# A change to a kernel

A Trainium2 kernel in raw Bass. Each change is traced through the code before it is run; then its result is given, and at the end why.

## The inputs

From the reference program:

~~~python
D_MODEL = 1024
BATCH = 1
SEQ = 1024
DEPTH = 1
DEC_BATCH = 8
DEC_SEQ = 1
PAST_LEN = 8192
PAGE_SIZE = 128
HEAD_DIM = 64
DSA_GROUPS = ((128, 1), (512, 4), (2048, 16))
DSA_HG = 4
DSA_NG = len(DSA_GROUPS)
DSA_HEADS = DSA_HG * DSA_NG
DSA_OUT = DSA_HG * HEAD_DIM
MLA_HEADS = 8
MLA_NOPE = 64
MLA_ROPE = 32
MLA_V = 64
MLA_Q_LORA = 384
MLA_KV_LORA = 256
MLA_ROW = MLA_KV_LORA + MLA_ROPE
MLA_OUT = MLA_HEADS * MLA_V
MLA_SCALE = (MLA_NOPE + MLA_ROPE) ** -0.5
ROPE_THETA = 10000.0
MEM_TOKENS = 256
MEM_HEADS = 4
MEM_HEAD_DIM = 64
MEM_WIDTH = MEM_HEADS * MEM_HEAD_DIM
D_FF = 4 * D_MODEL
REL_BUCKETS = 32
REL_MAX_DIST = 2048
EPS = 1e-6
Q_BLOCK = 128
IN_SIZES = (DSA_HEADS * HEAD_DIM,) * 3 + (MLA_Q_LORA, MLA_KV_LORA, MLA_ROPE, D_MODEL, D_MODEL)
IN_WIDTH = sum(IN_SIZES)
kernel_name = 'hybrid_dilated_mla_memory_decoder_step'
~~~

The reference program's inputs, by name, type and shape:

~~~text
x_prompt: float32 [1, 1024, 1024]
x_sample: float32 [8, 1, 1024]
mem_prompt: float32 [1, 256, 1024]
cache_dsa_w128: float32 [1, 8, 128, 2, 4, 64]
cache_dsa_w512: float32 [1, 8, 512, 2, 4, 64]
cache_dsa_w2048: float32 [1, 8, 2048, 2, 4, 64]
cache_mla: float32 [1, 640, 128, 288]
cache_mem_kv: float32 [1, 8, 256, 2, 4, 64]
page_table: int32 [8, 64]
rel_bias: float32 [32, 12]
g_mix: float32 [1, 1024]
w_in: float32 [1, 1024, 5024]
g_q: float32 [1, 384]
w_uq: float32 [1, 384, 768]
g_kv: float32 [1, 256]
w_uk: float32 [1, 256, 8, 64]
w_uv: float32 [1, 256, 8, 64]
w_pa: float32 [1, 256, 1024]
w_pb: float32 [1, 512, 1024]
w_o: float32 [1, 1024, 1024]
g_cross: float32 [1, 1024]
g_mem: float32 [1, 1024]
w_cq: float32 [1, 1024, 256]
w_ckv: float32 [1, 1024, 512]
w_co: float32 [1, 256, 1024]
g_mlp: float32 [1, 1024]
w_up: float32 [1, 1024, 4096]
w_down: float32 [1, 4096, 1024]
g_final: float32 [1024]
~~~

## The kernel

This version passes the check below. Parts that the changes do not touch are left out, as marked.

~~~python
from contextlib import ExitStack
import numpy as np
import concourse.bass as bass
from concourse import mybir
F32 = mybir.dt.float32
F32R = mybir.dt.float32r
I32 = mybir.dt.int32
ALU = mybir.AluOpType
ACT = mybir.ActivationFunctionType
AX_X = mybir.AxisListType.X
AX_XY = mybir.AxisListType.XY
P = 128
D = 1024
KD = D // P
SEQ = 1024
NB = 8
T = SEQ + NB
# ... lines 18 to 27 left out
TAPS = 128
GW = HG * HD
DSA_W = NG * GW
VROW = 3 * P - 1
# ... lines 32 to 34 left out
H = 8
NOPE, ROPE, VD = 64, 32, 64
QL, KL = 384, 256
ROW = KL + ROPE
MLA_SCALE = (NOPE + ROPE) ** -0.5
PAST, PAGE = 8192, 128
NPAGES = PAST // PAGE
UNIT = 16
UPB = NPAGES // UNIT
NU = NB * UPB
RG = UNIT // 4
SQ = 32
JG = 2
JN = UNIT // JG
CB = ROW // SQ
CG = 3
AS = 4
PARTS = UPB * 4
# ... lines 53 to 55 left out
MT = MEM // P
# ... lines 57 to 61 left out
QKV_CH = OFF_CQ // P
LAT_CH = (QL + KL) // P
C_ID, C_SWAP, C_CAUSAL, C_HM, C_E = 0, P, 2 * P, 3 * P, 3 * P + 8
C_FLIP = C_E + 8
C_W = C_FLIP + P
def sub(a, *dims):
    return bass.AP(tensor=a.tensor, offset=a.offset, ap=[list(a.ap[0])] + [list(d) for d in dims])
class Carve:
    def __init__(self, tensor, width):
        self.tensor, self.width, self.at = tensor, width, 0
# ... lines 72 to 82 left out
class Link:
    def __init__(self, eng, sem):
        self.eng, self.sem, self.n = eng, sem, 0
    def __call__(self, ins):
        self.n += 1
        ins.then_inc(self.sem, 1)
        self.eng.wait_ge(self.sem, self.n)
# ... lines 90 to 96 left out
def at(i, n=1):
# ... lines 98 to 111 left out
def stage_dsa(nc, ins, outs, dsa, upper, top, sem, sb, ps, mats, ones, qkvT, oaT, obT, rel_scr, rec_scr, s_out,
              n_out, ident_n):
    units = class_tiles()
    NUN = len(units)
    ident = mats[:, C_ID:C_ID + P]
# ... lines 117 to 126 left out
    HB = NB // 2
# ... lines 128 to 136 left out
        def _(pe):
            for c in range(QKV_CH):
                last = nc.tensor.transpose(ps[0:NB, 2 + c // 4, (c % 4) * P:(c % 4 + 1) * P],
                                           qkvT[:, c, SEQ:T], ident)
            last.then_inc(s_turned, 1)
        @block.gpsimd
        def _(pool):
            nc.gpsimd.memset(q_two[:].bitcast(F32), 0.0).then_inc(s_parts, 1)
            nc.gpsimd.tensor_tensor(pick_b[:], mats[0:LO + NB, C_ID:C_ID + NB], mats[0:LO + NB, C_ID + LO:C_ID + LO + NB],
                                    ALU.add).then_inc(s_parts, 1)
        @block.vector
        def _(dve):
            dve.wait_ge(s_turned, 1)
            flat = ps[0:NB, 2:7, :].rearrange("p b n -> p (b n)")
            nc.vector.tensor_copy(skv[:].rearrange("p a n -> p (a n)"), flat[:, 0:3 * DSA_W]).then_inc(s_copied, 1)
            dve.wait_ge(s_parts, 2)
            nc.vector.tensor_copy(q_two[0:NB, :], flat[:, 0:DSA_W]).then_inc(s_parts, 1)
            dve.wait_ge(s_parts, 3)
            nc.vector.tensor_tensor(q_two[LO:LO + NB, :], flat[:, 0:DSA_W], q_two[0:NB, :].bitcast(F32), ALU.subtract)
        @block.sync
        def _(sp):
            for f in range(2):
                load_taps(sp, f, 0)
            sp.wait_ge(s_copied, 1)
            for g, (w, _d) in enumerate(GROUPS):
                for which in range(2):
                    sp.dma_start(outs[f"s_dsa_w{w}"][0, :, w - 1, which].rearrange("b h d -> b (h d)"),
                                 skv[:, 1 + which, g * GW:(g + 1) * GW]).then_inc(s_kept, 16)
    with ExitStack() as st:
        NK = 4
        ROWS = NB * HG
        prod = sb(st, "s_prod", [P, NG, GW])
# ... lines 169 to 171 left out
        stat = sb(st, "s_stat", [ROWS, 4])
# ... lines 173 to 180 left out
        q_spread, q_used, own, tapped = sem("s_q_spread"), sem("s_q_used"), sem("s_own"), sem("s_tapped")
# ... lines 182 to 187 left out
            def _(sp):
                for b in range(NB):
                    a = rel_scr[0:1, P - 1:P]
                    src = bass.AP(tensor=a.tensor, offset=a.offset, ap=[[VROW, HG], [HG * VROW, NG], [1, TAPS + 1]])
                    sp.dma_start(sbias[b * HG:(b + 1) * HG], src).then_inc(bias_in, 16)
                for f in range(2):
                    sp.wait_ge(k_used, (f + 1) * HB)
                    load_taps(sp, f, 1)
                sp.wait_ge(s_kept, 16 * 2 * NG)
            @block.gpsimd
            def _(pool):
                nc.gpsimd.memset(pd[:], 0.0).then_inc(cleared, 1)
# ... lines 200 to 250 left out
            def _(act):
                act.wait_ge(maxed, 1)
                nc.scalar.activation(sfull[:].rearrange("p g n -> p (g n)"), sfull[:].rearrange("p g n -> p (g n)"),
                                     ACT.Exp, bias=stat[:, 1:2], accum_out=stat[:, 2:3]).then_inc(s_exp, 1)
# ... lines 255 to 318 left out
        return bass.AP(tensor=a.tensor, offset=a.offset, ap=[[1, P], [VROW, HG], [1, n]])
    with ExitStack() as st:
        kst = sb(st, "kst", [P, 2, GW])
        turned, copied, k_copied = sem("kv_turned"), sem("kv_copied"), sem("k_copied_out")
# ... lines 323 to 359 left out
            def _(act):
                for u in range(NUN):
                    act.wait_ge(turned, u + 1)
                    nc.scalar.activation(vtok[:, u, :], ps[:, u % 2, 256:512], ACT.Copy).then_inc(copied, 1)
                for g in range(2):
                    act.wait_ge(flipped, 2 * g + 2)
                    nc.scalar.activation(tab01[:, g].rearrange("p h n -> p (h n)"),
                                         ps[:, 2 + 2 * g:4 + 2 * g, :].rearrange("p a n -> p (a n)"), ACT.Copy)
                act.wait_ge(flipped, 5)
                nc.scalar.activation(tab2[:].rearrange("p h n -> p (h n)"), ps[:, 6, :], ACT.Copy)
            @block.vector
            def _(dve):
                for n, u in enumerate(kunits):
                    dve.wait_ge(turned, u + 1)
                    if n >= 2:
                        dve.wait_ge(k_stored[n % 2], n // 2 * 16)
                    nc.vector.tensor_copy(kst[:, n % 2, :], ps[:, 6 + n % 2, 0:GW]).then_inc(k_copied, 1)
# ... lines 377 to 393 left out
    rec = sb(outer, "dsa_rec", [P, NUN, 2 * HG])
# ... lines 395 to 398 left out
        scored, biased, own = sem("dsa_scored"), sem("dsa_biased"), sem("dsa_own")
        maxed, probs, turned = sem("dsa_maxed"), sem("dsa_probs"), sem("dsa_turned")
# ... lines 401 to 403 left out
            def _(sp):
                for u, (g, i, q, _prev, d) in enumerate(units):
                    sp.wait_ge(probs, u + 1)
                    if g == 0:
                        dst = rec_scr[i * P:(i + 1) * P, g, :]
                    elif g == 1:
                        dst = rec_scr[:, g, :].rearrange("(n r) f -> r n f", r=d)[i // 2, (i % 2) * P:(i % 2 + 1) * P]
                    else:
                        dst = rec_scr[:, g, :].rearrange("(n r) f -> r n f", r=d // 2)[i]
                    sp.dma_start(dst, rec[:, u, :]).then_inc(rec_out, 16)
# ... lines 414 to 523 left out
def stage_mla(nc, ins, outs, top, sem, sb, ps, mats, ones, gq, gkv, latT, lat, obT, part_scr, s_copy, end_phase,
              s_out, n_out,
              ident_n, eps, oaT, rec_scr, merge, qkvT, dsa, upper, row_of, sub_row):
    ident = mats[:, C_ID:C_ID + P]
    o_of, arena, rt, outer, rec_out, n_rec = merge
    low = Carve(qkvT[:].rearrange("p c t -> p (c t)"), QKV_CH * T)
    wuv = low([P, 2, H * VD])
    srow = low([NB, ROW])
    qs = low([P, 2, NB, 32])
    BH = NB * H
    rnew = low([BH, ROW])
    part = latT[:].rearrange("p c t -> p (c t)")[0:BH, 0:PARTS * (KL + 2)].rearrange("p (n f) -> p n f", n=PARTS)
    tab_in, sub_made, sub_masked = sem("page_tab_in"), sem("page_sub_made"), sem("page_sub_masked")
    lat_flat = latT[:].rearrange("p c t -> p (c t)")
    qq = lat_flat[:, (LAT_CH + 1) * T - CB * NB * 32:].rearrange("p (k b h) -> p k b h", k=CB, b=NB)
    first_rows = low([P, UNIT * ROW])
    above_first = low.at
# ... lines 541 to 549 left out
    sq = take([P, 3, T])
# ... lines 551 to 560 left out
    wl = small[:, 0:96].rearrange("p (t g h) -> p t g h", t=QT, g=NG)
# ... lines 562 to 568 left out
    own = sem("mla_own")
    squared, added, sums, rooted, inverted = (sem("lat_squared"), sem("lat_added"), sem("lat_sums"), sem("lat_rooted"),
                                              sem("lat_inverted"))
# ... lines 572 to 575 left out
    shifted, weighed, ready = sem("mrg_shifted"), sem("mrg_weighed"), sem("mrg_ready")
# ... lines 577 to 587 left out
    with nc.Block() as block, nc.allow_non_contiguous_dma(reason="weights as they lie"):
# ... lines 589 to 739 left out
        def _(pool):
            nc.gpsimd.memset(qs[:], 0.0).then_inc(qs_zeroed, 1)
            n = 0
            for r, (f, g) in enumerate(rounds):
                if g:
                    pool.wait_ge(scaled, r + 1)
                    if n:
                        pool.wait_ge(w_added, n)
                    o = oaT[:, :, f * HC:(f + 1) * HC]
                    nc.gpsimd.tensor_tensor(o, o, o_of[g][:, :, f * HC:(f + 1) * HC], ALU.add).then_inc(w_added, 1)
                    n += 1
# ... lines 751 to 841 left out
        stat = sb(st, "mla_stat", [P, 4, 4])
        k_made, k_copied = sem("k_made"), sem("k_copied")
        qh_set, q0_set, kr_set, pool_own = sem("qh_set"), sem("q0_set"), sem("kr_set"), sem("mla_pool_own")
        scored, own, maxed, probs = sem("mla_scored"), sem("mla_own2"), sem("mla_maxed"), sem("mla_probs")
        inverted = sem("mla_inverted")
        turned = [sem("mla_turned_lo"), sem("mla_turned_hi")]
# ... lines 848 to 1056 left out
    with ExitStack() as st:
        low.at = above_first
# ... lines 1059 to 1064 left out
        acc = sb(st, "smla_acc", [P, AS, KL + 2])
        negm = sb(st, "smla_negm", [P, 2])
        q_now = sb(st, "q_now", [P, 2, CB, 32])
        landed = [sem(f"pages_in{v}") for v in range(UPB)]
        turned, used = ([sem(f"smla_{x}{k}") for k in range(CG)] for x in ("rt_turned", "rt_used"))
        q_set = sem("q_set")
        pe_at = [sem("smla_pe_at_scores"), sem("smla_pe_at_probs")]
        maxed, probs, own = sem("smla_maxed"), sem("smla_probs"), sem("smla_own")
        p_turned, p_copied, valued, acced = (sem("smla_p_turned"), sem("smla_p_copied"), sem("smla_valued"),
                                             sem("smla_acced"))
        stored = [sem(f"part_out{a}") for a in range(AS)]
        def rows_in(eng, b, v):
            if v:
                eng.wait_ge(landed[v], (b + 1) * 16)
            elif isinstance(b, int) and b == 0:
                eng.wait_ge(first_in, 16)
            else:
                eng.wait_ge(landed[0], b * 16)
        part_in, rnew_in = sem("part_in"), sem("rnew_in")
# ... lines 1084 to 1103 stand in the diff
                    if u >= UPB:
                        pool.wait_ge(valued, u - (UPB - 1))
                    pool.indirect_dma_start(
                        rows[u % UPB][:].rearrange("p n f -> p (n f)"), None, cache_rows,
                        bass.IndirectOffsetOnAxis(ap=row_of[:, u:u + 1], axis=0)).then_inc(landed[u % UPB], 16)
            @block.tensor
            def _(pe):
                def score(u, s, lo, hi):
# ... lines 1112 to 1114 left out
                    for k in range(lo, hi):
                        pe.wait_ge(turned[k], u + 1)
# ... lines 1117 to 1197 left out
            def _(dve):
                def turn(u, k):
# ... lines 1200 to 1203 left out
                    nc.vector.transpose(rt[:, k * n:(k + 1) * n],
                                        rows[v][:, :, k * n * SQ:(k + 1) * n * SQ].rearrange("p n (c f) -> p c n f", c=n)
                                        ).then_inc(turned[k], 1)
                def row_max(u):
# ... lines 1208 to 1210 left out
                    nc.vector.tensor_reduce(acc[half[s], u % AS, KL:KL + 1], ps[half[s], 0:4, 0:JN * SQ], AX_XY, ALU.max).then_inc(own, 1)
                    dve.wait_ge(own, u + 1)
                    nc.vector.tensor_scalar(negm[half[s], s:s + 1], acc[half[s], u % AS, KL:KL + 1], -MLA_SCALE, None,
                                            ALU.mult).then_inc(maxed, 1)
                for a in range(AS):
                    nc.vector.memset(acc[half[1 - a % 2], a, KL:KL + 2], 0.0)
                for k in range(CG):
                    turn(0, k)
                for u in range(NU):
                    if u + 1 < NU:
                        for k in range(CG - 1):
                            turn(u + 1, k)
# ... lines 1223 to 1316 stand in the diff
        xnl = sb(up, "mlp_xn_lo", [P, KD, T], F32R)
    y_all = sb(st, "y", [P, KD, T])
    y = y_all[:].rearrange("p c t -> p (c t)")[:, 0:QT * D].rearrange("p (s d) -> p s d", s=QT)
    ssum, rstd = obT[:, 2], obT[:, 3]
# ... lines 1321 to 1323 left out
    wl = sb(st, "mlp_w_lo", [P, 2, KD, P], F32R)
    raw = oaT.rearrange("p c t -> p (c t)")[:, 0:2 * D].rearrange("p (s k n) -> p s k n", s=2, k=KD)
    sq = obT[:, 0:2, :]
# ... lines 1327 to 1330 left out
    h_squared, h_summed = sem("mlp_h_squared"), sem("mlp_h_summed")
    squared, u_hi, u_lo = sem("u_squared"), sem("mlp_u_hi"), sem("mlp_u_lo")
# ... lines 1333 to 1359 left out
        sp.dma_start(gb, bass.AP(tensor=g.tensor, offset=g.offset, ap=[[0, P], [1, D]])).then_inc(g_in, 16)
# ... lines 1361 to 1439 left out
        def step(i, last=False):
# ... lines 1441 to 1464 left out
    def vectors(dve):
# ... lines 1466 to 1498 left out
        def step(i, last=False):
# ... lines 1500 to 1522 left out
        for t in range(QT + 1):
            n = rows_of(t)
            if t in (0, QT // 2, QT):
# ... lines 1526 to 1528 left out
                nc.vector.reciprocal(f_stat[0:n, 1, cols], f_stat[0:n, 0, cols]).then_inc(f_inverted, 1)
# ... lines 1530 to 1533 left out
            nc.vector.scalar_tensor_tensor(
# ... lines 1535 to 1544 stand in the diff
        return ps[:, 3 * s:3 * s + 3, 0:TC]
    def pieces(a):
        return a.rearrange("p (a t) -> p a t", a=NT)
    with ExitStack() as mg:
# ... lines 1549 to 1553 left out
        with ExitStack() as st:
            wh = sb(st, "gate_w_hi", [P, 2, KD, P], F32R)
            wl = sb(st, "gate_w_lo", [P, 2, KD, P], F32R)
# ... lines 1557 to 1560 left out
            rstd_in, weighed = sem("rstd_in"), sem("gate_weighed")
# ... lines 1562 to 1569 left out
            with nc.Block() as block:
                @block.sync
                def _(sp):
                    def step(i):
                        for j, (off, w, kc) in enumerate(((OFF_GA, w_pa, 2), (OFF_GB, w_pb, 4))):
                            if not isinstance(i, int):
                                sp.wait_ge(prod, i * 2 + (j - 1))
                            sp.dma_start(wp[:, j, 0:kc], w[:, :, at(i * P, P)]).then_inc(w_in_p[j], 16)
                            at_least(sp, lo_made[j], i)
                            sp.dma_start(raw[:, j], w_in[:, :, at(i * P + off, P)]).then_inc(landed[j], 16)
                    step(0)
                    sp.dma_start(rstd[:], rstd_scr).then_inc(rstd_in, 16)
# ... lines 1582 to 1586 left out
                    sp.wait_ge(h_in, 16)
                @block.gpsimd
# ... lines 1589 to 1594 stand in the diff
                def _(pe):
                    def gate_product(i, j):
                        at_least(pe, lo_made[j], i + 1)
                        at_least(pe, weighed, i * 2 + j)
# ... lines 1599 to 1604 stand in the diff
                        at_least(pe, w_in_p[j], i * 16 + 16)
                        at_least(pe, prod_read, i * 2 + j)
                        src, kc = (oaT, 2) if j == 0 else (obT, 4)
                        for k in range(kc):
                            for t in range(NT):
                                last = nc.tensor.matmul(ps[:, 3 + t, 0:TC], wp[:, j, k, :],
                                                        src[:, k, t * TC:(t + 1) * TC], start=(k == 0),
                                                        stop=(k == kc - 1))
                        last.then_inc(prod, 1)
# ... lines 1614 to 1623 stand in the diff
                def _(act):
                    def upper(i, j):
                        at_least(act, landed[j], i * 16 + 16)
                        if j == 0:
                            at_least(act, gate, i * 2 - 1 if not isinstance(i, int) else 0)
# ... lines 1629 to 1631 left out
                    def sigmoid(j, m):
                        act.wait_ge(weighed, m)
# ... lines 1634 to 1640 stand in the diff
                    steps(act, KD, step)
                    sigmoid(1, 2 * KD)
                @block.vector
                def _(dve):
# ... lines 1645 to 1648 left out
                    def gated(i, j, m):
                        dve.wait_ge(gate, m)
                        at_least(dve, prod_read, m - 1)
                        nc.vector.tensor_tensor(pieces(sg[:, j]), banks(0), pieces(rstd[:]), ALU.mult
                                                ).then_inc(weighed, 1)
                        dve.wait_ge(gate_read, m)
                        dve.wait_ge(prod, m)
                        nc.vector.tensor_tensor(pieces(tmp[:, j]), pieces(sg[:, j]), banks(1),
                                                ALU.mult).then_inc(prod_read, 1)
                        if j == 1:
# ... lines 1659 to 1674 stand in the diff
            wh = sb(st, "wo_hi", [P, 2, KD, P], F32R)
            wl = sb(st, "wo_lo", [P, 2, KD, P], F32R)
            landed = wo_landed
            hi_made, lo_made, made, added = ([sem(f"wo_{x}{s}") for s in range(2)]
                                             for x in ("w_hi", "w_lo", "made", "added"))
            m_hi, m_lo, squared = sem("merged_hi"), sem("merged_lo"), sem("h_squared")
            summed = sem("h_summed")
            ssum, sq = oaT[:, 0], obT[:, 0:2]
            with nc.Block() as block:
                @block.sync
                def _(sp):
                    for c in range(2, KD):
                        s = c % 2
                        sp.wait_ge(lo_made[s], c // 2)
                        sp.dma_start(raw[:, s], w_o[:, :, c * P:(c + 1) * P]).then_inc(landed[s], 16)
# ... lines 1690 to 1723 left out
                def _(dve):
# ... lines 1725 to 1733 left out
                    def sums(c):
# ... lines 1735 to 1737 left out
                        nc.vector.tensor_tensor(h, h, banks(s), ALU.add).then_inc(added[s], 1)
                    for k in range(2):
                        merged(k)
                    for c in range(KD):
# ... lines 1742 to 1747 left out
                        if c == 0:
                            for k in range(2, KD):
                                merged(k)
                        else:
                            sums(c - 1)
                            if c >= 3:
                                add_square(c - 2)
# ... lines 1755 to 1760 stand in the diff
        qcT = sb(ca, "qcT", [P, 2, T])
        mkT = sb(ca, "mkT", [P, 2, MEM])
        mkv = sb(ca, "mkv", [P, MT, W2])
        with ExitStack() as st:
# ... lines 1765 to 1773 left out
            stat = sb(st, "mem_stat", [P, 3, MT])
            mem_in, w_in, own = sem("mem_in"), sem("cross_w_in"), sem("mem_own")
            wcq_in = [sem("wcq_in0"), sem("wcq_in1")]
            squared, turned, copied = sem("mem_squared"), sem("mem_turned"), sem("mem_copied")
# ... lines 1778 to 1783 left out
                def _(sp):
                    w_cq = ins["w_cq"][0].rearrange("(k p) n -> p k n", p=P)
                    sp.dma_start(wcq[:, :, 0:P], w_cq[:, :, 0:P]).then_inc(wcq_in[0], 16)
                    sp.dma_start(mem[:], ins["mem_prompt"][0].rearrange("(t p) d -> p t d", p=P)).then_inc(mem_in, 16)
                    sp.dma_start(wcq[:, :, P:GW], w_cq[:, :, P:GW]).then_inc(wcq_in[1], 16)
                    sp.dma_start(wkv[:], ins["w_ckv"][0].rearrange("(k p) n -> p k n", p=P)).then_inc(w_in, 16)
                    sp.wait_ge(kv_copied, MT)
                    sp.dma_start(outs["p_mem_kv"][0, 0].rearrange("(t p) a h d -> p t (a h d)", p=P), mkv[:]).then_inc(s_out, 16)
                    n_out[0] += 1
# ... lines 1793 to 1889 left out
        with ExitStack() as st:
            ROWS = NB * HG
            LO = 32
            HB = NB // 2
# ... lines 1894 to 1902 left out
            prod = sb(st, "cs_prod", [P, MT, GW])
# ... lines 1904 to 1908 left out
            scored, own, maxed, probs = sem("ca_scored"), sem("ca_own"), sem("ca_maxed"), sem("ca_probs")
            normed, turned, pt_a, pt_v = sem("ca_normed"), sem("ca_turned"), sem("ca_pt_a"), sem("ca_pt_v")
            summed, oc_hi, oc_lo = sem("ca_summed"), sem("ca_oc_hi"), sem("ca_oc_lo")
            q_turned, q_set, q_spread, q_used, s_set = (sem("cs_q_turned"), sem("cs_q_set"), sem("cs_q_spread"),
# ... lines 1913 to 1917 left out
            vs_copied, vs_turned = sem("cs_vs_copied"), sem("cs_vs_turned")
# ... lines 1919 to 1925 stand in the diff
            (mlp_feed, mlp_products, mlp_scalars, mlp_vectors, mlp_scale_x, mlp_upper_w, mlp_lower_x, mlp_lower_w) = stage_mlp(
                nc, ins, outs, sem, sb, mlp, ps, ones, eps, gains, oaT, obT, hT, xnh, product3, ident, banks, pieces,
                s_copy, s_out, n_out, added, h_summed)
            def sample_out(a, h):
                part = slice(HD * (h % 2), HD * (h % 2) + HD)
                return (a[part, h // 2, SEQ:T].rearrange("p (f j) -> p f j", f=2),
                        sub(ps[part, 7, (h // 2) * P + h:(h // 2) * P + h + 1], [2 * P, 2], [32, HB]))
            with nc.Block() as block:
                @block.sync
                def _(sp):
                    sp.dma_start(wco[:], ins["w_co"][0].rearrange("(k p) n -> p k n", p=P)).then_inc(wco_in, 16)
                    for b in range(NB):
                        sp.dma_start(kvt[:, b], ins["cache_mem_kv"][0, b].rearrange("(t p) a h d -> p t (a h d)", p=P)).then_inc(kv_in[b], 16)
                    mlp_feed(sp)
                @block.gpsimd
                def _(pool):
                    nc.gpsimd.memset(q_two[:].bitcast(F32), 0.0).then_inc(s_set, 1)
                    nc.gpsimd.tensor_tensor(pick_b[:], mats[0:LO + NB, C_ID:C_ID + NB], mats[0:LO + NB, C_ID + LO:C_ID + LO + NB],
                                            ALU.add).then_inc(s_set, 1)
                    nc.gpsimd.memset(ptk[:], 0.0).then_inc(s_set, 1)
                    for c in range(1, KD):
# ... lines 1947 to 1953 stand in the diff
                        if u >= 2:
                            pe.wait_ge(probs, u - 1)
                        for h in range(HG):
                            part = slice(HD * (h % 2), HD * (h % 2) + HD)
                            last = nc.tensor.matmul(ps[:, 2 * (u % 2) + h % 2, (h // 2) * MEM:(h // 2 + 1) * MEM],
                                                    qcT[part, h // 2, u * P:(u + 1) * P], mkT[part, h // 2, :],
# ... lines 1960 to 2049 left out
                def _(act):
# ... lines 2051 to 2061 left out
                    for u in range(QT + 1):
# ... lines 2063 to 2080 left out
                        if u == 7:
                            act.wait_ge(vs_turned, 1)
                            for h in range(HG):
                                out, src = sample_out(oh, h)
                                last = nc.scalar.activation(out, src, ACT.Copy)
# ... lines 2086 to 2094 stand in the diff
                @block.vector
                def _(dve):
                    link = Link(dve, own)
                    def front(u):
                        dve.wait_ge(scored, u + 1)
                        src = ps[:, 2 * (u % 2):2 * (u % 2) + 2, :].rearrange("p a (b n) -> p b a n", b=2)
# ... lines 2101 to 2188 left out
def build(nc, ins, outs):
    top = ExitStack()
    with top:
        phase_sems = []
        def sem(name):
            phase_sems.append(nc.alloc_semaphore(name=name))
            return phase_sems[-1]
        def end_phase():
            nc.clear_and_free_semaphores(list(phase_sems))
            phase_sems.clear()
            nc.all_engine_barrier()
        def sb(stack, name, shape, dt=F32):
            return stack.enter_context(nc.sbuf_tensor(name, shape, dt))
        def dram(name, shape):
            return nc.dram_tensor(name, shape, F32, kind="Internal").ap()
        ps = top.enter_context(nc.psum_tensor("ps", [P, 8, 512], F32))
        mats = sb(top, "mats", [P, C_W])
        ones = sb(top, "ones", [P, P])
        gains = sb(top, "gains", [P, 5, KD])
        gq = sb(top, "gq", [P, 3])
        gkv = sb(top, "gkv", [P, 2])
        eps = sb(top, "eps", [P, 1])
        xnh = sb(top, "xn_hi", [P, KD, T], F32R)
        ident = mats[:, C_ID:C_ID + P]
        x_scr = dram("x_scr", [P, KD, T])
        xnl_scr = dram("xnl_scr", [P, KD, T])
        rstd_scr = dram("rstd_scr", [P, T])
        rel_scr = dram("rel_scr", [NTAB * HG, VROW])
        rec_scr = dram("rec_scr", [SEQ, NG, 2 * HG])
        part_scr = dram("part_scr", [NU, P, KL + 2])
        s_copy = top.enter_context(nc.semaphore("s_copy"))
        s_out = top.enter_context(nc.semaphore("s_out"))
        n_out = [0]
        def ident_n(n):
            return mats[0:n, C_ID:C_ID + n]
# ... lines 2224 to 2229 left out
        def norm_stage(name, src, dst, gain, chunks, lo=0, hi=T, pieces=NT, loads=None):
# ... lines 2231 to 2242 left out
                        def _(sp):
                            loads(sp)
                    @block.scalar
                    def _(act):
                        for t in range(pieces):
                            nc.scalar.activation(dst[:, 0:chunks, cols[t]], src[:, 0:chunks, cols[t]],
                                                 ACT.Square).then_inc(squared, 1)
                        for t in range(pieces):
                            act.wait_ge(spread, t + 1)
                            nc.scalar.activation(root[:, t, :], ps[:, t, 0:width], ACT.Sqrt,
                                                 bias=eps[:, 0:1],
                                                 scale=1.0 / (chunks * P)).then_inc(rooted, 1)
                    @block.tensor
                    def _(pe):
                        for t in range(pieces):
                            pe.wait_ge(summed, t + 1)
                            nc.tensor.matmul(ps[:, t, 0:width], ones[:], ssum[:, t, :],
                                             start=True, stop=True).then_inc(spread, 1)
# ... lines 2261 to 2277 left out
        oaT = sb(top, "oaT", [P, 2, T])
        obT = sb(top, "obT", [P, 4, T])
        lat, dsa, upper, inp = ExitStack(), ExitStack(), ExitStack(), ExitStack()
        latT = sb(lat, "latT", [P, LAT_CH + 1, T])
# ... lines 2282 to 2285 left out
        hT, squares = qkvT[:, QKV_CH - KD:QKV_CH], qkvT[:, 0:QT + 1, 0:D]
# ... lines 2287 to 2303 left out
                def _(sp):
                    sp.dma_start(mats[:], ins["const_mats"]).then_inc(mats_in, 16)
                    for t in range(QT + 1):
                        n = P if t < QT else NB
                        src = ins["x_prompt"][0, t * P:(t + 1) * P, :] if t < QT else ins["x_sample"][:, 0, :]
                        if t >= XS:
                            sp.wait_ge(x_turned, t - XS + 1)
                            sp.wait_ge(squared, t - XS + 1)
                        sp.dma_start(xt[0:n, t % XS, :], src).then_inc(x_in[t % XS], 16)
# ... lines 2313 to 2385 left out
        with inp:
# ... lines 2387 to 2401 left out
            with nc.Block() as block, nc.allow_non_contiguous_dma(reason="narrow rope columns"):
# ... lines 2403 to 2460 left out
                def _(dve):
# ... lines 2462 to 2493 left out
                        drain(0, c // 2, out_of(c))
# ... lines 2495 to 2503 stand in the diff
        'cache_mem_kv', 'page_table', 'rel_bias', 'g_mix', 'w_in', 'g_q', 'w_uq', 'g_kv', 'w_uk', 'w_uv', 'w_pa',
        'w_pb', 'w_o', 'g_cross', 'g_mem', 'w_cq', 'w_ckv', 'w_co', 'g_mlp', 'w_up', 'w_down', 'g_final']
_OUTS = [('y_prompt', (1, SEQ, D)), ('y_sample', (NB, 1, D)),
         ('p_dsa_w128', (1, 1, 128, 2, HG, HD)), ('p_dsa_w512', (1, 1, 512, 2, HG, HD)),
         ('p_dsa_w2048', (1, 1, SEQ, 2, HG, HD)), ('p_mla_rows', (1, 1, SEQ, ROW)),
# ... lines 2509 to 2511 left out
def constants():
    f = np.float32
    mats = np.zeros((P, C_W), f)
# ... lines 2515 to 2547 left out
def kernel(**inputs):
# ... lines 2549 to 2551 left out
    arrays, ins, outs = {}, {}, {}
    for name, a in [(n, inputs[n]) for n in _INS] + list(constants().items()):
        a = np.ascontiguousarray(a)
        arrays[f"in_{name}"] = a
        ins[name] = nc.dram_tensor(f"in_{name}", a.shape, mybir.dt.from_np(a.dtype), kind="ExternalInput").ap()
    for name, shape in _OUTS:
        outs[name] = nc.dram_tensor(f"out_{name}", shape, F32, kind="ExternalOutput").ap()
# ... lines 2559 to 2561 left out
~~~

## The check

Each version is built for the chip and then run in the instruction-level simulator with its race detector on. The run must end, and the outputs must be finite and agree with the reference within bounds. A version can fail by a data race, a semaphore race, a deadlock, NaN or inf, wrong values, a read of memory that it has not written, or a refusal by the build. The simulator fills memory that was never written with NaN and refuses most reads of bytes that still belong to an earlier tile.

## Change 1, to the kernel above

~~~diff
--- before.py
+++ after.py
@@ -1084,20 +1084,27 @@
         with nc.Block() as block:
             @block.sync
             def _(sp):
-                for u in range(NU):
-                    sp.wait_ge(acced, u + 1)
-                    sp.dma_start(part_scr[u], acc[:, u % AS, :]).then_inc(stored[u % AS], 16)
+                def fetch(b):
+                    for a in range(AS):
+                        sp.wait_ge(stored[a], 16 * UPB // AS * (b + 1))
+                    src = part_scr[UPB * b, 0:1, 0:1]
+                    sp.dma_start(part[b * H:(b + 1) * H, 0:PARTS - 1],
+                                 bass.AP(tensor=src.tensor, offset=src.offset,
+                                         ap=[[KL + 2, H], [32 * (KL + 2), PARTS - 1], [1, KL + 2]])).then_inc(part_in, 16)
                 for b in range(NB):
                     r = outs["s_mla_rows"][0, b, 0:1, 0:1]
                     sp.dma_start(rnew[b * H:(b + 1) * H, :],
                                  bass.AP(tensor=r.tensor, offset=r.offset, ap=[[0, H], [1, ROW]])).then_inc(rnew_in, 16)
-                for a in range(AS):
-                    sp.wait_ge(stored[a], 16 * NU // AS)
-                for b in range(NB):
-                    a = part_scr[UPB * b, 0:1, 0:1]
-                    sp.dma_start(part[b * H:(b + 1) * H],
-                                 bass.AP(tensor=a.tensor, offset=a.offset,
-                                         ap=[[KL + 2, H], [32 * (KL + 2), PARTS], [1, KL + 2]])).then_inc(part_in, 16)
+                for u in range(NU):
+                    sp.wait_ge(acced, u + 1)
+                    sp.dma_start(part_scr[u], acc[:, u % AS, :]).then_inc(stored[u % AS], 16)
+                    if u >= UPB and u % UPB == 1:
+                        fetch(u // UPB - 1)
+                fetch(NB - 1)
+                src = part_scr[UPB - 1, P - 32:P - 31, 0:1]
+                sp.dma_start(part[:, PARTS - 1],
+                             bass.AP(tensor=src.tensor, offset=src.offset,
+                                     ap=[[UPB * P * (KL + 2), NB], [KL + 2, H], [1, KL + 2]])).then_inc(part_in, 16)
             @block.gpsimd
             def _(pool):
                 for u in range(1, NU):
@@ -1223,94 +1230,94 @@
                     row_max(u)
                     if u + 1 < NU:
                         turn(u + 1, CG - 1)
-    with ExitStack() as st:
-        qtok = sb(st, "qtok", [BH, ROW])
-        qsc = sb(st, "mm_qsc", [P, 3, BH])
-        prod = sb(st, "mm_prod", [BH, ROW])
-        m = sb(st, "mm_m", [BH, PARTS + 1])
-        w = sb(st, "mm_w", [BH, PARTS + 1])
-        wl = sb(st, "mm_wl", [BH, PARTS + 1])
-        stat = sb(st, "mm_stat", [BH, 4])
-        wn = sb(st, "mm_wn", [BH, PARTS + 1])
-        HALF = PARTS // 2
-        accm = sb(st, "mm_acc", [BH, KL])
-        diag = sb(st, "mm_diag", [BH, PARTS + 1 - HALF, BH])
-        added = sem("mm_added")
-        olS = sb(st, "olS", [P, 2, BH])
-        q_packed, q_turned, own = sem("q_packed"), sem("qtok_turned"), sem("mm_own")
-        shifted, weighed, done, turned = sem("mm_shifted"), sem("mm_weighed"), sem("mm_done"), sem("mm_turned")
-        copied, unlat = sem("mm_copied"), sem("mm_unlat")
-        with nc.Block() as block:
-            @block.tensor
-            def _(pe):
-                pe.wait_ge(q_packed, 1)
-                for c in range(2):
-                    nc.tensor.transpose(ps[0:BH, 0, c * P:(c + 1) * P], qsc[:, c, :], ident)
-                nc.tensor.transpose(ps[0:BH, 0, KL:ROW], qsc[0:ROPE, 2, :], ident_n(ROPE)).then_inc(q_turned, 1)
-                pe.wait_ge(done, 1)
-                for i in range(HALF, PARTS + 1):
-                    for c in range(2):
-                        rec = part[:, i, c * P:(c + 1) * P] if i < PARTS else rnew[:, c * P:(c + 1) * P]
-                        nc.tensor.matmul(ps[:, 1 + c, 0:BH], rec, diag[:, i - HALF, :], start=(i == HALF), stop=False)
-                pe.wait_ge(added, 1)
-                for c in range(2):
-                    last = nc.tensor.matmul(ps[:, 1 + c, 0:BH], accm[:, c * P:(c + 1) * P], ident_n(BH), start=False,
-                                            stop=True)
-                last.then_inc(turned, 1)
-                pe.wait_ge(copied, 1)
-                for h in range(H):
-                    for c in range(2):
-                        last = nc.tensor.matmul(ps[0:VD, 3, h * NB:(h + 1) * NB], wuv[:, c, h * VD:(h + 1) * VD],
-                                                sub(olS[:, c, h:h + 1], [H, NB]), start=(c == 0), stop=(c == 1))
-                last.then_inc(unlat, 1)
-            @block.scalar
-            def _(act):
-                act.wait_ge(shifted, 1)
-                nc.scalar.activation(w[:], m[:], ACT.Exp, bias=stat[:, 1:2], scale=MLA_SCALE).then_inc(weighed, 1)
-            @block.vector
-            def _(dve):
-                link = Link(dve, own)
-                for c in range(2):
-                    nc.vector.tensor_copy(qsc[:, c, :].rearrange("p (b h) -> p b h", b=NB), qs[:, c, :, 0:H])
-                nc.vector.tensor_copy(qsc[0:ROPE, 2, :].rearrange("p (b h) -> p b h", b=NB),
-                                      qq[0:ROPE, CB - 1, :, 0:H]).then_inc(q_packed, 1)
-                dve.wait_ge(q_turned, 1)
-                link(nc.vector.tensor_copy(qtok[:], ps[0:BH, 0, 0:ROW]))
-                dve.wait_ge(rnew_in, 16 * NB)
-                link(nc.vector.tensor_tensor(prod[:], qtok[:], rnew[:], ALU.mult))
-                link(nc.vector.tensor_reduce(m[:, PARTS:PARTS + 1], prod[:], AX_X, ALU.add))
-                dve.wait_ge(part_in, 16 * NB)
-                for s in range(2):
-                    for to in range(2):
-                        n, k = 4 * s + JG * s, 4 * s + JG * to
-                        last = nc.vector.tensor_copy(sub(m[:, k:k + 1], [8, UPB // 2], [1, JG]),
-                                                     sub(part[:, n, KL:KL + 1], [8 * (KL + 2), UPB // 2], [KL + 2, JG]))
+    low.at = above_first - UNIT * ROW
+    qtok = low([BH, ROW])
+    qsc = low([P, 3, BH])
+    prod = low([BH, ROW])
+    m = low([BH, PARTS + 1])
+    w = low([BH, PARTS + 1])
+    wl = low([BH, PARTS + 1])
+    stat = low([BH, 4])
+    wn = low([BH, PARTS + 1])
+    HALF = PARTS // 2
+    accm = low([BH, KL])
+    diag = low([BH, PARTS + 1 - HALF, BH])
+    olS = low([P, 2, BH])
+    added = sem("mm_added")
+    q_packed, q_turned, own = sem("q_packed"), sem("qtok_turned"), sem("mm_own")
+    shifted, weighed, done, turned = sem("mm_shifted"), sem("mm_weighed"), sem("mm_done"), sem("mm_turned")
+    copied, unlat, merged = sem("mm_copied"), sem("mm_unlat"), sem("mm_merged")
+    def pe_turn(pe):
+        pe.wait_ge(q_packed, 1)
+        for c in range(2):
+            nc.tensor.transpose(ps[0:BH, 6, c * P:(c + 1) * P], qsc[:, c, :], ident)
+        nc.tensor.transpose(ps[0:BH, 6, KL:ROW], qsc[0:ROPE, 2, :], ident_n(ROPE)).then_inc(q_turned, 1)
+    def pe_lat(pe):
+        pe.wait_ge(done, 1)
+        for i in range(HALF, PARTS + 1):
+            for c in range(2):
+                rec = part[:, i, c * P:(c + 1) * P] if i < PARTS else rnew[:, c * P:(c + 1) * P]
+                nc.tensor.matmul(ps[:, 6 + c, 0:BH], rec, diag[:, i - HALF, :], start=(i == HALF), stop=False)
+        pe.wait_ge(added, 1)
+        for c in range(2):
+            last = nc.tensor.matmul(ps[:, 6 + c, 0:BH], accm[:, c * P:(c + 1) * P], ident_n(BH), start=False, stop=True)
+        last.then_inc(turned, 1)
+    def pe_unlat(pe):
+        pe.wait_ge(copied, 1)
+        for h in range(H):
+            for c in range(2):
+                last = nc.tensor.matmul(ps[0:VD, 6, h * NB:(h + 1) * NB], wuv[:, c, h * VD:(h + 1) * VD],
+                                        sub(olS[:, c, h:h + 1], [H, NB]), start=(c == 0), stop=(c == 1))
+        last.then_inc(unlat, 1)
+    def act_weigh(act):
+        act.wait_ge(shifted, 1)
+        nc.scalar.activation(w[:], m[:], ACT.Exp, bias=stat[:, 1:2], scale=MLA_SCALE).then_inc(weighed, 1)
+    def dve_new(dve, link):
+        for c in range(2):
+            nc.vector.tensor_copy(qsc[:, c, :].rearrange("p (b h) -> p b h", b=NB), qs[:, c, :, 0:H])
+        nc.vector.tensor_copy(qsc[0:ROPE, 2, :].rearrange("p (b h) -> p b h", b=NB),
+                              qq[0:ROPE, CB - 1, :, 0:H]).then_inc(q_packed, 1)
+        dve.wait_ge(q_turned, 1)
+        link(nc.vector.tensor_copy(qtok[:], ps[0:BH, 6, 0:ROW]))
+        dve.wait_ge(rnew_in, 16 * NB)
+        link(nc.vector.tensor_tensor(prod[:], qtok[:], rnew[:], ALU.mult))
+        link(nc.vector.tensor_reduce(m[:, PARTS:PARTS + 1], prod[:], AX_X, ALU.add))
+    def dve_weigh(dve, link):
+        dve.wait_ge(part_in, 16 * (NB + 1))
+        for s in range(2):
+            for to in range(2):
+                n, k = 4 * s + JG * s, 4 * s + JG * to
+                last = nc.vector.tensor_copy(sub(m[:, k:k + 1], [8, UPB // 2], [1, JG]),
+                                             sub(part[:, n, KL:KL + 1], [8 * (KL + 2), UPB // 2], [KL + 2, JG]))
+        link(last)
+        link(nc.vector.tensor_reduce(stat[:, 0:1], m[:], AX_X, ALU.max))
+        nc.vector.tensor_scalar(stat[:, 1:2], stat[:, 0:1], -MLA_SCALE, None, ALU.mult).then_inc(shifted, 1)
+        dve.wait_ge(weighed, 1)
+        nc.vector.tensor_tensor(wl[:, 0:PARTS], w[:, 0:PARTS], part[:, :, KL + 1], ALU.mult)
+        link(nc.vector.tensor_copy(wl[:, PARTS:PARTS + 1], w[:, PARTS:PARTS + 1]))
+        link(nc.vector.tensor_reduce(stat[:, 2:3], wl[:], AX_X, ALU.add))
+        link(nc.vector.reciprocal(stat[:, 3:4], stat[:, 2:3]))
+        link(nc.vector.tensor_scalar(wn[:], w[:], stat[:, 3:4], None, ALU.mult))
+        nc.vector.tensor_tensor(diag[:], sub(mats[0:BH, C_ID:C_ID + 1], [0, PARTS + 1 - HALF], [1, BH]),
+                                sub(wn[:, HALF:HALF + 1], [1, PARTS + 1 - HALF], [0, BH]), ALU.mult).then_inc(done, 1)
+    def dve_sum(dve, link):
+        link(nc.vector.tensor_scalar(accm[:], part[:, 0, 0:KL], wn[:, 0:1], None, ALU.mult))
+        for i in range(1, HALF):
+            last = nc.vector.scalar_tensor_tensor(out=accm[:], in0=part[:, i, 0:KL], scalar=wn[:, i:i + 1],
+                                                  in1=accm[:], op0=ALU.mult, op1=ALU.add)
+            if i < HALF - 1:
                 link(last)
-                link(nc.vector.tensor_reduce(stat[:, 0:1], m[:], AX_X, ALU.max))
-                nc.vector.tensor_scalar(stat[:, 1:2], stat[:, 0:1], -MLA_SCALE, None, ALU.mult).then_inc(shifted, 1)
-                dve.wait_ge(weighed, 1)
-                nc.vector.tensor_tensor(wl[:, 0:PARTS], w[:, 0:PARTS], part[:, :, KL + 1], ALU.mult)
-                link(nc.vector.tensor_copy(wl[:, PARTS:PARTS + 1], w[:, PARTS:PARTS + 1]))
-                link(nc.vector.tensor_reduce(stat[:, 2:3], wl[:], AX_X, ALU.add))
-                link(nc.vector.reciprocal(stat[:, 3:4], stat[:, 2:3]))
-                link(nc.vector.tensor_scalar(wn[:], w[:], stat[:, 3:4], None, ALU.mult))
-                nc.vector.tensor_tensor(diag[:], sub(mats[0:BH, C_ID:C_ID + 1], [0, PARTS + 1 - HALF], [1, BH]),
-                                        sub(wn[:, HALF:HALF + 1], [1, PARTS + 1 - HALF], [0, BH]), ALU.mult).then_inc(done, 1)
-                link(nc.vector.tensor_scalar(accm[:], part[:, 0, 0:KL], wn[:, 0:1], None, ALU.mult))
-                for i in range(1, HALF):
-                    last = nc.vector.scalar_tensor_tensor(out=accm[:], in0=part[:, i, 0:KL], scalar=wn[:, i:i + 1],
-                                                          in1=accm[:], op0=ALU.mult, op1=ALU.add)
-                    if i < HALF - 1:
-                        link(last)
-                last.then_inc(added, 1)
-                dve.wait_ge(turned, 1)
-                nc.vector.tensor_copy(olS[:], ps[:, 1:3, 0:BH]).then_inc(copied, 1)
-                dve.wait_ge(unlat, 1)
-                for odd in range(2):
-                    nc.vector.tensor_copy(obT[VD * odd:VD * odd + VD, :, SEQ:T],
-                                          sub(ps[0:VD, 3, odd * NB:odd * NB + 1], [2 * NB, H // 2], [1, NB]))
+        last.then_inc(added, 1)
+    def dve_out(dve):
+        dve.wait_ge(turned, 1)
+        nc.vector.tensor_copy(olS[:], ps[:, 6:8, 0:BH]).then_inc(copied, 1)
+        dve.wait_ge(unlat, 1)
+        for odd in range(2):
+            nc.vector.tensor_copy(obT[VD * odd:VD * odd + VD, :, SEQ:T],
+                                  sub(ps[0:VD, 6, odd * NB:odd * NB + 1], [2 * NB, H // 2], [1, NB])).then_inc(merged, 1)
     dsa.close()
     lat.close()
+    return own, merged, pe_turn, pe_lat, pe_unlat, act_weigh, dve_new, dve_weigh, dve_sum, dve_out
 def stage_mlp(nc, ins, outs, sem, sb, st, ps, ones, eps, gains, oaT, obT, hT, xnh, product3, ident, banks, pieces,
               s_copy, s_out, n_out, co_added, co_summed):
     with ExitStack() as up:
@@ -1535,10 +1542,10 @@
                 out=dst.rearrange("p (a n) -> p a n", a=2), in0=ps[0:n, lo:lo + 2, :], scalar=f_stat[0:n, 1, t:t + 1],
                 in1=gb[0:n].rearrange("p (a n) -> p a n", a=2), op0=ALU.mult, op1=ALU.mult).then_inc(y_copied, 1)
     return feed, products, scalars, vectors, scale_x, upper_w, lower_x, lower_w
-def stage_rest(nc, ins, outs, top, sem, sb, ps, mats, ones, eps, gains, oaT, obT, x_scr, xnl_scr, rstd_scr, s_copy, s_out, n_out, ident_n,
+def stage_rest(nc, ins, outs, mm, top, sem, sb, ps, mats, ones, eps, gains, oaT, obT, x_scr, xnl_scr, rstd_scr, s_copy, s_out, n_out, ident_n,
                norm_stage, end_phase, xnh, product3):
     ident = mats[:, C_ID:C_ID + P]
-    end_phase()
+    mm_own, merged, mm_turn, mm_lat, mm_unlat, mm_weigh, mm_new, mm_weights, mm_sum, mm_out = mm
     hT = sb(top, "hT", [P, KD, T])
     h_in = sem("h_in")
     def banks(s):
@@ -1589,6 +1596,7 @@
                 def _(pool):
                     for k in range(KD):
                         pool.dma_start(xnl[:, k, :], xnl_scr[:, k, :]).then_inc(xnl_in[k], 16)
+                    pool.wait_ge(merged, 2)
                     pool.dma_start(hT[:], x_scr).then_inc(h_in, 16)
                     pool.wait_ge(h_in, 16)
                 @block.tensor
@@ -1599,6 +1607,8 @@
                         for k in range(KD):
                             if isinstance(i, int) and j == 0:
                                 pe.wait_ge(xnl_in[k], 16)
+                            if isinstance(i, int) and j == 1 and k == KD // 2:
+                                mm_lat(pe)
                             last = product3(ps[:, 0:3], wh[:, j, k, :], wl[:, j, k, :], xnh, xnl, k, KD - 1)
                         last.then_inc(gate, 1)
                     def branch_product(i, j):
@@ -1614,10 +1624,14 @@
                     def step(i):
                         for j in range(2):
                             if isinstance(i, int) and j == 0:
+                                mm_turn(pe)
                                 branch_product(i, j)
                                 gate_product(i, j)
                             else:
                                 gate_product(i, j)
+                                if isinstance(i, int):
+                                    mm_unlat(pe)
+                                    pe.wait_ge(merged, 2)
                                 branch_product(i, j)
                     steps(pe, KD, step)
                 @block.scalar
@@ -1634,7 +1648,9 @@
                         nc.scalar.activation(sg[:, j], sg[:, j], ACT.Sigmoid).then_inc(gate_read, 1)
                     def step(i):
                         upper(i, 0)
-                        if not isinstance(i, int):
+                        if isinstance(i, int):
+                            mm_weigh(act)
+                        else:
                             sigmoid(1, i * 2)
                         upper(i, 1)
                         sigmoid(0, i * 2 + 1)
@@ -1659,16 +1675,24 @@
                             dve.wait_ge(prod_read, m)
                             nc.vector.tensor_tensor(mT[:, at(i, 1), :].rearrange("p c t -> p (c t)"),
                                                     tmp[:, 0], tmp[:, 1], ALU.add).then_inc(own, 1)
+                    link = Link(dve, mm_own)
                     def step(i):
+                        if isinstance(i, int):
+                            mm_new(dve, link)
                         lower(i, 0)
-                        if not isinstance(i, int):
+                        if isinstance(i, int):
+                            mm_weights(dve, link)
+                        else:
                             gated(i - 1, 1, i * 2)
                         lower(i, 1)
                         if isinstance(i, int):
+                            mm_sum(dve, link)
                             dve.wait_ge(rstd_in, 16)
-                        if not isinstance(i, int):
+                        else:
                             dve.wait_ge(own, i)
                         gated(i, 0, i * 2 + 1)
+                        if isinstance(i, int):
+                            mm_out(dve)
                     steps(dve, KD, step)
                     gated(KD - 1, 1, 2 * KD)
         with ExitStack() as st:
@@ -1755,6 +1779,7 @@
                     sums(KD - 1)
                     add_square(KD - 2)
                     add_square(KD - 1)
+    end_phase()
     with ExitStack() as mlp, ExitStack() as ca:
         rstd = oaT[:, 1]
         W2 = 2 * GW
@@ -1919,7 +1944,7 @@
             w_hi, w_lo = sem("wco_w_hi"), sem("wco_w_lo")
             made, added = ([sem(f"wco_{x}{s}") for s in range(2)] for x in ("made", "added"))
             squared, h_summed = sem("wco_squared"), sem("wco_summed")
-            ssum, sq = obT[:, 2], obT[:, 0:2]
+            ssum, sq = obT[:, 2], (obT[:, 0], obT[:, 1], obT[:, 3])
             w_half = [slice(0, D // 2), slice(D // 2, D)]
             st.close()
             ca.close()
@@ -1947,7 +1972,7 @@
                         pool.wait_ge(squared, c + 1)
                         if c >= 2:
                             pool.wait_ge(h_summed, c - 1)
-                        nc.gpsimd.tensor_tensor(ssum, ssum, sq[:, c % 2], ALU.add).then_inc(h_summed, 1)
+                        nc.gpsimd.tensor_tensor(ssum, ssum, sq[c % 3], ALU.add).then_inc(h_summed, 1)
                 @block.tensor
                 def _(pe):
                     def score(u):
@@ -2086,9 +2111,9 @@
                             last.then_inc(s_oc_hi, 1)
                     for c in range(KD):
                         mlp_scale_x(act, c)
-                        if c >= 3:
-                            act.wait_ge(h_summed, c - 2)
-                        nc.scalar.activation(ssum if c == 0 else sq[:, c % 2], hT[:, c], ACT.Square).then_inc(squared, 1)
+                        if c >= 4:
+                            act.wait_ge(h_summed, c - 3)
+                        nc.scalar.activation(ssum if c == 0 else sq[c % 3], hT[:, c], ACT.Square).then_inc(squared, 1)
                         if c in (1, 3):
                             mlp_upper_w(act, c // 2)
                     mlp_scalars(act)
@@ -2495,9 +2520,9 @@
                     drain(1, N_CH // 2 - 1, out_of(N_CH - 1))
         merge = stage_dsa(nc, ins, outs, dsa, upper, top, sem, sb, ps, mats, ones, qkvT, oaT, obT, rel_scr, rec_scr, s_out,
                   n_out, ident_n)
-        stage_mla(nc, ins, outs, top, sem, sb, ps, mats, ones, gq, gkv, latT, lat, obT, part_scr, s_copy, end_phase, s_out, n_out,
+        mm = stage_mla(nc, ins, outs, top, sem, sb, ps, mats, ones, gq, gkv, latT, lat, obT, part_scr, s_copy, end_phase, s_out, n_out,
                   ident_n, eps, oaT, rec_scr, merge, qkvT, dsa, upper, row_of, sub_row)
-        stage_rest(nc, ins, outs, top, sem, sb, ps, mats, ones, eps, gains, oaT, obT, x_scr, xnl_scr, rstd_scr, s_copy, s_out, n_out,
+        stage_rest(nc, ins, outs, mm, top, sem, sb, ps, mats, ones, eps, gains, oaT, obT, x_scr, xnl_scr, rstd_scr, s_copy, s_out, n_out,
                    ident_n, norm_stage, end_phase, xnh, product3)
         end_phase()
 _INS = ['x_prompt', 'x_sample', 'mem_prompt', 'cache_dsa_w128', 'cache_dsa_w512', 'cache_dsa_w2048', 'cache_mla',
~~~

### Trace

1. Hunks in order.
 - Sync queue of the page block: `rnew` loads move ahead of the unit loop; `part` loads become per-batch `fetch(b)` over `0:PARTS - 1`, plus one last load of `part[:, PARTS - 1]`. Semaphores `stored`, `part_in`, `rnew_in`.
 - Merge block: buffers move from `sb(st, ...)` to `low(...)` at `above_first - UNIT * ROW`; PSUM banks 0–3 become 6–7; the body becomes closures; `merged` is new.
 - `stage_rest`: takes `mm`; `end_phase()` moves behind the output projection; `hT` load waits `merged`; closures are called in trip 0 of PE, ACT and DVE.
 - Cross block: `sq` goes from two slots to three, `obT[:, 3]` being the third; the wait becomes `h_summed >= c - 3`.
 - `build`: passes `mm`.

2. Constants. UPB = 64/16 = 4, NU = 32, PARTS = 16, AS = 4, BH = 64, CB = 9, LAT_CH = 5. `latT` row: 6*1032 = 6192 floats. `part` takes 16*258 = 4128 floats, and `qq` begins at 6192 − 2304 = 3888. These overlap. Does an early `fetch` destroy live `qq`? `fetch` writes n = 0..14, ending at 15*258 = 3870, below 3888. Only n = 15 (3870–4128) touches `qq` k = 0. That load follows `fetch(NB - 1)`, which needs every `stored` at 16*8, thus every `acced`, thus every score. The later `qq` read is `qq[0:ROPE, CB - 1]`, floats 5936 and up. No overlap there.

3. Can `fetch`'s waits be met by other increments? At u = 5, `fetch(0)` waits `stored[0..3] >= 16`. Issued by then: u = 0,4 on slot 0; 1,5 on slot 1; 2 and 3 alone. The Trainium skill's DMA page warns that two in-flight DMAs on one semaphore can fill a count between them. For slot 0, u = 4 is issued after `wait_ge(acced, 5)`, and unit 4 overwrites `acc` slot 0, which must follow the completed store of u = 0. That reuse wait lies in left-out lines (1208–1210 or nearby). Without it the earlier kernel would race on `acc` itself, so the count 16 is known before u = 4 goes out. Middle, u = 17: `fetch(3)` wants 64; u = 16 and 17 are the fifth of their slots, each behind the fourth. Last: `fetch(7)` wants 128, and all 8 stores per slot make 128. The SP stall at u = 5 waits only on already issued stores, so no cycle.

4. Addresses. `fetch` source: base `part_scr[4b]`, steps 258 × 8, 32*258 × 15, 1 × 258; n = 14 is row 448 of 512 across four contiguous units. Correct. The last load: base unit 3, row 96, steps 4*128*258 × 8, 258 × 8. Correct: unit 4b+3, row 96 + h. Its destination is shape [64, 258] against a source of [8, 8, 258]; counts are equal (16512). Could the builder want equal shapes? Other printed loads match theirs dimension for dimension. The skill's DMA page describes copies whose two sides split their dims differently, so the chip takes it; the builder's rule is not shown. This remains a risk.

5. `rnew` now loads at the beginning from `s_mla_rows`. Its writer and the wait on it are in left-out lines. The old place also had no printed wait on that output, only `acced`. The destination is its own carve, so only the DRAM source is open.

6. `part_in` total: 8 + 1 loads, `16 * (NB + 1)` = 144. Agrees.

7. Placement. `low` carves in floats: wuv 1024, srow 288, qs 512, rnew 288, total 2112 floats = 8448 bytes; then `first_rows`. `low.at = above_first - UNIT * ROW` = 2112, so new buffers lie over `first_rows`: 288+192+288+17*3+4+17+256+576+128 = 1800 floats, ending at 3912, far under `above_first` 6720. They are first written in the gate block, after the page block. Fine there.

8. After `dsa.close(); lat.close()` these bytes are handed out again. `hT` is 8*1032*4 = 33024 bytes; if it begins at `latT` (24768, with `row_of` and `sub_row` between it and `qkvT`) it covers `qkvT` bytes 0–8096: `part`, `qq`, `wuv`, `qs`, most of `rnew`. It is written by `pool.dma_start(hT[:], x_scr)` behind `pool.wait_ge(merged, 2)`. `merged` follows `unlat` on DVE, which follows PE's `wuv` and `olS` reads, themselves behind `copied`, `turned`, `done`. Every reader is closed.

9. What covers `qkvT` bytes 8096–15648? That is the first allocation of `mg`, in left-out lines 1549–1553. If it is `mT`, the first write is `mT[:, at(i, 1), :]` by DVE in `gated(0, 1)`, after `mm_out` in DVE order, with PE and ACT readers already waited for through `unlat` and `weighed`. If it were `raw`, the DMA of `step(0)` would race with `qtok`. The exact choice of `low.at` right above `rnew` fits `mT`, but the line is not visible.

10. PSUM. `banks(0)` is 0–2 and `banks(1)` 3–5; the merge uses 6 and 7. `mm_lat` sits inside the gate's accumulation at k = 4, but the skill's PSUM page clears written-bits only in the bank of the output, so banks 0–2 keep their sums. Bank 6 in turn: transposes, `qtok` read (linked, before `done`), accumulation, `olS` copy (`copied`), `unlat` products, read. Each handoff has a semaphore.

11. Deadlock on trip 0. DVE: `mm_new` needs `q_turned`, PE's first act, needing `q_packed`. `lower(0,0)`; `mm_weights` raises `shifted`; ACT, past `upper(0,0)`, raises `weighed`. `lower(0,1)` may need `upper(0,1)`, which ACT reaches next. `mm_sum` raises `added`. `gated(0,0)` needs gate 1, prod 1 and `gate_read` 1; PE gives both products before j = 1 and ACT's `sigmoid(0,1)` needs the gate's `weighed` 1, just raised. PE `gate_product(0,1)` passes `weighed >= 1`, reaches `mm_lat` with `done` and `added` set. DVE `mm_out` gets `turned`; PE `mm_unlat` gets `copied`; DVE raises `merged` twice; PE goes on to `branch_product(0,1)`. No cycle.

12. Name binding. The closures read `weighed`, `turned`, `own`, `copied` of `stage_mla` at call time; the last bindings are the `mm_` semaphores. `link` is one object across the three DVE closures that take it, so its count runs on.

13. Moved `end_phase()`. Live semaphores now include the page, gate and projection ones together; the total cannot be formed. Waits on `h_in`, `xnl_in`, `rstd_in` and `part_in` are completed before the clear. Any later use of a projection semaphore is not printed; later names (`added`, `h_summed`, `summed`) are allocated anew.

14. `sq` rotation. Slots: c = 1→obT1, 2→obT3, 3→obT0, 4→obT1. c = 4 waits `h_summed >= 1`, which is the sum of c = 1; c = 7 waits 4, the sum of c = 4. Right. `obT[:, 3]` is also `rstd` of the MLP, formed only after the sum completes.

15. Weighing. No printed line gives a fault. The riskiest access is the `hT` load over `part` and `wuv`, closed by `pool.wait_ge(merged, 2)`. Open: the neighbour of `hT` in `mg`, the shape split of the last load, the semaphore total. A pass is the likelier forecast, with a data race next.

Verdict before the run: it passes the check (chance of passing: 70 in 100).

### Result

The version passed the check.

## Why change 1 passed

A near version failed with a data race:

~~~text
RaceCondition: Single-core race (core 0)
WRITE(latT) without proper synchronization with prior op READ(latT) which is Activation instruction #372, but this WRITE is only synchronized with Activation instructions through #371. The current op is SDMA packets on HWDGE queue of SP (qSPDynamicHW) engines 0,1,2,3,4,5,6,7 (#192 on engine 0).
Prior Instruction I-7393 : ACT Activation wait:S[smla_rt_used2]>=7 out=[dt.float32@q_now_set:[[576, 128], [1, 288]]] in=[dt.float32@latT_set+3952:[[6192, 128], [256, 9], [1, 32]], 0, 1, 0] func=ActivationFunctionType.Copy  update:S[q_set]++1
[cut]
~~~

From that version to this one:

~~~diff
--- before.py
+++ after.py
@@ -1089,7 +1089,7 @@
                         sp.wait_ge(stored[a], 16 * UPB // AS * (b + 1))
                     src = part_scr[UPB * b, 0:1, 0:1]
-                    sp.dma_start(part[b * H:(b + 1) * H],
+                    sp.dma_start(part[b * H:(b + 1) * H, 0:PARTS - 1],
                                  bass.AP(tensor=src.tensor, offset=src.offset,
-                                         ap=[[KL + 2, H], [32 * (KL + 2), PARTS], [1, KL + 2]])).then_inc(part_in, 16)
+                                         ap=[[KL + 2, H], [32 * (KL + 2), PARTS - 1], [1, KL + 2]])).then_inc(part_in, 16)
                 for b in range(NB):
                     r = outs["s_mla_rows"][0, b, 0:1, 0:1]
@@ -1102,4 +1102,8 @@
                         fetch(u // UPB - 1)
                 fetch(NB - 1)
+                src = part_scr[UPB - 1, P - 32:P - 31, 0:1]
+                sp.dma_start(part[:, PARTS - 1],
+                             bass.AP(tensor=src.tensor, offset=src.offset,
+                                     ap=[[UPB * P * (KL + 2), NB], [KL + 2, H], [1, KL + 2]])).then_inc(part_in, 16)
             @block.gpsimd
             def _(pool):
@@ -1280,5 +1284,5 @@
         link(nc.vector.tensor_reduce(m[:, PARTS:PARTS + 1], prod[:], AX_X, ALU.add))
     def dve_weigh(dve, link):
-        dve.wait_ge(part_in, 16 * NB)
+        dve.wait_ge(part_in, 16 * (NB + 1))
         for s in range(2):
             for to in range(2):
~~~

`part` and `qq` share `latT`. A row of `latT` is 6 × 1032 = 6192 floats; `part` fills floats 0 to 4128 and `qq` starts at 6192 − 9·8·32 = 3888. Slot 15 of `part` therefore covers 3870 to 4128, across `qq`'s k = 0 plane (3888 to 4144), while slots 0 to 14 end at 3870.

The near version's `fetch` wrote all `PARTS` slots while units were still running. Its message names the pair: an SP DMA write to `latT` against an Activation read at `latT_set+3952` into `q_now`. 3952 − 3888 = 64 = 2 × 32, so the read is batch 2's queries, and k = 0 of it lies inside slot 15. The write was ordered only through Activation #371, one short of #372. The early `fetch(0)`, issued after `acced` 6, is the likely writer.

This version limits `fetch` to `0:PARTS - 1` and loads `part[:, PARTS - 1]` after `fetch(NB - 1)`, which waits for all `stored` at 128. By then every unit is done, so the `q_now` copies are behind it (the linking lines are left out). `16 * (NB + 1)` counts the ninth load. The remaining read of `qq`, `CB - 1`, starts at 5936.

The rule, from the code and the message: a DMA may not overwrite bytes whose reader it is not ordered after.

On a chip. No chip run of this version is shown, and a pass in the simulator leaves that open.

The trace in hindsight. The forecast was right. Step 2 decided it: 3870, 3888, 4128 and 5936 all recount, and it found the very overlap on which the near version failed. It did not name the reader that the message gives, the Activation copy into `q_now`, and step 15 ranked the `hT` load as riskier.

Step 12 is false in "The closures read `weighed`, `turned`, `own`, `copied`": no closure reads `own`; it is only returned and reaches `Link(dve, mm_own)`.

Steps 3, 5, 8, 9 and 13 rested in part on left-out lines; step 9's `mT` is a guess. The pass settles, for the build and simulator, the shape split of step 4, the semaphore total of step 13, and that no race was reported on `hT`'s neighbour. It does not show which buffer that is.

To carry over. When a load into a buffer carved from shared bytes is moved earlier, compute both carves' ranges in elements, and hold back the slots that overlap until the other carve's last reader of the overlapping bytes is waited for, recounting the completion wait.
